# A change to a kernel

A Trainium2 kernel in Tile for eight cores. Each change is traced through the code before it is run; then its result is given, and at the end why.

## The inputs

From the reference program:

~~~python
D_MODEL = 1024
BATCH = 1
SEQ = 512
DEPTH = 2
N_META = 16
MIX_WIDTH = D_MODEL
ATTN_WIDTH = MIX_WIDTH // 2
CONV_WIDTH = MIX_WIDTH - ATTN_WIDTH
HEAD_DIM = 64
N_Q_HEADS = ATTN_WIDTH // HEAD_DIM
N_KV_HEADS = 2
GROUP = N_Q_HEADS // N_KV_HEADS
KV_WIDTH = N_KV_HEADS * HEAD_DIM
CONV_GROUPS = 8
CONV_K = 3
WINDOW = 128
BLOCK = 128
LEAD_PAD = BLOCK - N_META
ROPE_THETA = 500000.0
ROT_DIM = HEAD_DIM // 4
D_FF = 4 * D_MODEL
IN_WIDTH = ATTN_WIDTH + 2 * KV_WIDTH + 3 * CONV_WIDTH
EPS = 1e-6
kernel_name = 'hymba_swa_sink_shortconv_sandwich'
_drawn_inputs = setup_float32
def setup_float32(seed: int = 0) -> dict:
    key = jax.random.key(0)
    ks = jax.random.split(key, 16)
    f32 = jnp.float32
    def nrm(k, shape, scale):
        return jax.random.normal(k, shape, f32) * scale
    def gain(k, shape):
        return 1.0 + 0.05 * jax.random.normal(k, shape, f32)
    return {
        'x': nrm(ks[0], (BATCH, SEQ, D_MODEL), 1.0),
        'meta_tokens': nrm(ks[1], (N_META, D_MODEL), 1.0),
        'mix_pre_g': gain(ks[2], (DEPTH, D_MODEL)),
        'w_in': nrm(ks[3], (DEPTH, D_MODEL, IN_WIDTH), D_MODEL ** -0.5),
        'conv_w': nrm(ks[4], (DEPTH, CONV_K, CONV_WIDTH), CONV_K ** -0.5),
        'sinks': nrm(ks[5], (DEPTH, N_Q_HEADS), 0.5),
        'attn_out_g': gain(ks[6], (DEPTH, ATTN_WIDTH)),
        'conv_out_g': gain(ks[7], (DEPTH, CONV_WIDTH)),
        'w_out': nrm(ks[8], (DEPTH, MIX_WIDTH, D_MODEL), MIX_WIDTH ** -0.5),
        'mix_post_g': gain(ks[9], (DEPTH, D_MODEL)),
        'mlp_pre_g': gain(ks[10], (DEPTH, D_MODEL)),
        'w_up': nrm(ks[11], (DEPTH, D_MODEL, D_FF), D_MODEL ** -0.5),
        'w_down': nrm(ks[12], (DEPTH, D_FF, D_MODEL), D_FF ** -0.5),
        'mlp_post_g': gain(ks[13], (DEPTH, D_MODEL)),
    }
def setup_float32(seed=0):
    import zlib
    import numpy as np
    out = dict(_drawn_inputs(seed))
    spreads = {}
    factors = {'sinks': 8.0}
    for name, (base, spread) in spreads.items():
        noise = np.random.default_rng([zlib.crc32(name.encode()), seed]).standard_normal(out[name].shape)
        drawn = base * np.exp(spread * noise) if base else spread * noise
        out[name] = __import__('jax').numpy.asarray(drawn.astype(out[name].dtype))
    for name, factor in factors.items():
        out[name] = (out[name] * factor).astype(out[name].dtype)
    return out
def setup_inputs():
    return {k: jnp.asarray(v).astype(jnp.bfloat16) for k, v in setup_float32(0).items()}
~~~

## The kernel

This version passes the check below. Parts that the changes do not touch are left out, as marked.

~~~python
import numpy as np
import ml_dtypes
import concourse.bass as bass
from concourse import mybir
BF = mybir.dt.bfloat16
F32 = mybir.dt.float32
A = mybir.ActivationFunctionType
OP = mybir.AluOpType
ALL = ("core_a", "core_b", "hbm")
# ... lines 10 to 19 stand in the diff
def input_shard_spec():
    return {
        "w_up": (None, None, ALL),
        "w_down": (None, ALL, None),
# ... lines 24 to 26 left out
def _consts():
    ident = np.eye(128, dtype=np.float32)
# ... lines 29 to 42 left out
    cb = np.concatenate([ident, rot, mask], axis=1)
    return cb.astype(ml_dtypes.bfloat16), tab.astype(ml_dtypes.bfloat16)
LEAD = 3000
class Plan:
    LAT = {"PE": 190, "DVE": 130, "ACT": 140, "Pool": 150, "SP": 50, "DMA": 300}
    def __init__(self, slots):
        self.ops = []
# ... lines 50 to 57 stand in the diff
    def order(self):
        ops = self.ops
        n = len(ops)
        lastw, readers = {}, {}
# ... lines 62 to 90 left out
        left = {k: len(users[k]) for k in owner}
        free = {t: [0.0] * c for t, c in self.slots.items()}
        nd = [len(d) for d in deps]
        rt = [max([self.t0.get(k, 0) for k in o["r"]], default=0) for o in ops]
# ... lines 95 to 97 left out
        while ready:
            best = None
            for i in ready:
# ... lines 101 to 107 left out
                key = (s, rt[i] if o["eng"] == "DMA" else 0, -cp[i] - o["lead"], i)
# ... lines 109 to 114 left out
            if o["acq"]:
                f = free[o["acq"][0]]
                f.remove(min(f))
            e = s + o["dur"]
            eng_t[o["eng"]] = e
            o["start"], o["end"] = s, e
            out.append(i)
            for j in succ[i]:
                nd[j] -= 1
                rt[j] = max(rt[j], e + o["lat"])
                if nd[j] == 0:
                    ready.add(j)
            for k in set(o["r"]) | set(o["w"]):
                if k in left:
                    left[k] -= 1
                    if left[k] == 0:
                        free[owner[k]].append(e + o["lat"])
        assert len(out) == n
        return [ops[i] for i in out]
    def issue(self):
        for o in self.order():
            if o["fn"] is not None:
# ... lines 137 to 142 stand in the diff
    return 64 + cols * (0.54 if fast else 1.06)
def kernel(tc, ins, outs):
    nc = tc.nc
    x, out = ins["x"], outs[0]
    G8 = [list(range(8))]
    V, S, PE, SP, GP = nc.vector, nc.scalar, nc.tensor, nc.sync, nc.gpsimd
    CW = 128 + 16 + 3 * QB
# ... lines 150 to 154 left out
    with tc.sbuf_pool(name="sb", bufs=1) as sb, tc.sbuf_pool(name="wk", bufs=2) as wk, tc.psum_pool(name="ps", bufs=1) as ps:
        SLOTS = {"mm": 3, "s": 2, "t": 2, "o": 1}
        def psum(tag, shape, dt=F32):
            return ps.tile(shape, dt, name="ps_" + tag, tag=tag, bufs=SLOTS[tag])
        xt = sb.tile([QB, 6, D], BF, name="xt")
        cb = sb.tile([128, CW], BF, name="cb")
        gr = sb.tile([88, 128], BF, name="gr")
        tabt = sb.tile([128, 2 * L], BF, name="tabt")
        tab = tabt[64:80, :]
        snk = sb.tile([QB, 2], BF, name="snk")
        win = [sb.tile([128, 8, 384], BF, name=f"win{l}") for l in range(2)]
# ... lines 166 to 182 stand in the diff
            def win_load(l, eng, p, kv):
                wv = ins["w_in"][l].rearrange("(k p) c -> p k c", p=128)
                o4 = win[l][:].rearrange("p k (n c) -> p k n c", c=64)
                srcs = [(0, p * 64 + 768), (1, kv * 64 + 512), (4, p * 64 + 1792), (5, p * 64), (2, p * 64 + 1280), (3, kv * 64 + 640)]
                return [(lambda n=n, o=o: eng.dma_start(out=o4[:, :, n, :], in_=wv[:, :, bass.ds(o, 64)])) for n, o in srcs]
# ... lines 188 to 194 stand in the diff
            V.memset(onesd[:], 1.0 / D)
            wrm = sb.tile([128, 256], BF, name="wrm")
            GP.memset(wrm[:], 0.0)
            V.memset(gr[64:88, :], 0.0)
            pid = SP.partition_id()
            kvh = pid // 4
            for f in win_load(0, SP, pid, kvh):
                f()
            SP.dma_start(out=tab, in_=tab_d[:, :])
            for n, nm in ((1, "mix_post_g"), (2, "mlp_pre_g"), (3, "mlp_post_g")):
                GP.dma_start(out=gr[n * 16:(n + 1) * 16, :], in_=ins[nm][:, :].rearrange("l (k p) -> (l k) p", p=128))
# ... lines 206 to 228 stand in the diff
            V.memset(bd[64:128, 64:128], 1.0 / 512)
            ones128 = sb.tile([128, 128], BF, name="ones128")
            V.memset(ones128[:], 1.0 / 128)
# ... lines 232 to 255 stand in the diff
                if n == 0:
                    return gT0[:, l * 8:l * 8 + 8]
                return gT[:, (n - 1) * 16 + l * 8:(n - 1) * 16 + l * 8 + 8]
            def bc_d(ap, n):
# ... lines 260 to 266 stand in the diff
            def newp(key, tag, shape, dt=F32):
                E[key] = psum(tag, shape, dt)
                return E[key]
            def send(key_src, key_dst, dst, src, ns, **kw):
                def f():
                    sem = next(sem_it)
                    inc = cc.remote_dma_broadcast_einops(dst, src(), remote_sem=sem, **kw)
                    cc.wait_inc(sem, inc, acquire=[dst])
                P.add("Pool", 60, f, r=[key_src], w=[key_dst + ".q"], lat=400)
                P.add("DMA", ns, None, r=[key_dst + ".q"], w=[key_dst], lat=330)
            def f():
                t = newp("g0p", "t", [128, 16], BF)
                PE.transpose(t[:], gr[0:16, :], ident[0:16, 0:16])
            P.add("PE", 60, f, r=["g0", "cb"], w=["g0p"], acq=("t", "g0p"))
            P.add("DVE", 90, lambda: V.tensor_copy(gT0[:], E["g0p"][:]), r=["g0p"], w=["gT0"])
            def small_setup():
                def f():
                    t = newp("gp", "t", [128, 88], BF)
                    PE.transpose(t[:, 0:86], gr[0:86, :], ident[0:86, 0:86])
                P.add("PE", 60, f, r=["grest", "cb", "g0"], w=["gp"], acq=("t", "gp"))
                P.add("DVE", 130, lambda: V.tensor_copy(gT[:], E["gp"][:, 16:86]), r=["gp"], w=["gT"])
                def f():
                    V.tensor_scalar(snkf[:], snk[:], -1.0, None, op0=OP.mult)
                P.add("DVE", 70, f, r=["grest"], w=["snkf"])
                def f():
                    for l in range(2):
# ... lines 293 to 312 stand in the diff
                        junk = wup[1][0:QB, 0:2, :].rearrange("p a b -> p (a b)")
                        S.activation(junk, xt[:, blk, :], A.Square, scale=1.0 / 32, accum_out=E[f"ss.{c}"][:, b:b + 1])
                    P.add("ACT", 1050, f, r=[f"xt{blk}"], w=[f"ss.{c}{b}"])
                    def f(b=b, blk=blk):
                        tp = newp(f"xp.{blk}", "t", [128, 8, QB], BF)
                        for dc in range(8):
                            PE.transpose(tp[:, dc, :], xt[:, blk, dc * 128:(dc + 1) * 128], ident[0:QB, 0:QB])
                    P.add("PE", 8 * 50, f, r=[f"xt{blk}", "cb"], w=[f"xp.{blk}"], acq=("t", f"xp.{blk}"))
                    def f(b=b, blk=blk):
                        V.tensor_tensor(aT[:, :, blk * QB:(blk + 1) * QB], E[f"xp.{blk}"][:], bc_d(gvec(0, 0), QB), op=OP.mult)
                    P.add("DVE", 802, f, r=[f"xp.{blk}", "gT0"], w=[f"aT.{c}{b}"])
                def f():
                    t = new("rcl", [QB, NB], F32)
                    S.activation(t[:], E[f"ss.{c}"][:], A.Ln, bias=epst[0:QB])
                    t2 = new(f"rc.{c}", [QB, NB], F32)
# ... lines 328 to 357 stand in the diff
                def proj(m, dst):
                    for h in range(2):
                        def f(h=h):
                            if h == 0:
                                newp(f"p.{q}{m}", "mm", [128, T])
                            p = E[f"p.{q}{m}"]
                            for dc in range(4 * h, 4 * h + 4):
                                rhs = aT[:, dc, t0:t0 + T] if l == 0 else hall[c][:, :, dc, :]
                                PE.matmul(p[:], win[l][:, dc, m * 128:(m + 1) * 128], rhs, start=(dc == 0), stop=(dc == 7))
                        P.add("PE", pe(T, 4), f, r=akeys + [f"win{l}{m}"], w=[f"p.{q}{m}"], acq=("mm", f"p.{q}{m}") if h == 0 else None)
                    def f():
                        V.tensor_tensor(dst()[:], E[f"p.{q}{m}"][:], r1(), op=OP.mult)
                    P.add("DVE", dve(T), f, r=[f"p.{q}{m}", f"r1.{q}"], w=[f"m.{q}{m}"])
                def rope(m, dst):
                    def f():
                        cs = new(f"cs{m}.{q}", [128, 2, T])
                        d = dst()[64:80, :]
                        V.tensor_tensor(cs[64:80], d.unsqueeze(1).broadcast_to([16, 2, T]), tab2[:, :, t0:t0 + T], op=OP.mult)
                    P.add("DVE", dve(2 * T, True), f, r=[f"m.{q}{m}", "tab"], w=[f"cs.{q}{m}"])
                    def f():
                        rp = newp(f"ro.{q}{m}", "s", [128, T])
                        cs = E[f"cs{m}.{q}"]
                        PE.matmul(rp[64:80, :], ident[64:80, 64:80], cs[64:80, 0, :], start=True, stop=False)
                        PE.matmul(rp[64:80, :], rotm, cs[64:80, 1, :], start=False, stop=True)
                    P.add("PE", pe(T, 2), f, r=[f"cs.{q}{m}"], w=[f"ro.{q}{m}"], acq=("s", f"ro.{q}{m}"))
                    P.add("ACT", act(T), lambda: S.copy(dst()[64:80, :], E[f"ro.{q}{m}"][64:80, :]), r=[f"ro.{q}{m}"], w=[f"m.{q}{m}"])
                def bkc():
                    return bk[l][:, t0:t0 + T]
                def hq():
                    return E[f"hq.{q}"]
                def cv():
                    return E[f"cv.{q}"]
# ... lines 390 to 401 left out
                proj(1, mk_cv)
                def f():
                    vp = newp(f"vp.{q}", "t", [QB, NB, 64], BF)
# ... lines 405 to 431 stand in the diff
                        sp = newp(f"S.{qb}", "s", [QB, 3 * QB])
                        PE.matmul(sp[:, 0:n], hq()[64:128, b * QB:(b + 1) * QB], bk[l][64:128, k0:k0 + n], start=True, stop=True)
                    P.add("PE", pe(n), f, r=kk + [f"m.{q}2"], w=[f"S.{qb}"], acq=("s", f"S.{qb}"))
                    def f(c0=c0, n=n, qb=qb, sc=sc):
                        nm = new(f"nm.{qb}", [QB, 1], F32, bufs=6)
                        V.tensor_tensor_reduce(sc[:, c0:3 * QB], E[f"S.{qb}"][:, 0:n], maskt[:, c0:3 * QB], -0.125, snkf[:, l:l + 1], OP.add, OP.min, nm[:])
                    P.add("DVE", 130 + n * 1.06, f, r=[f"S.{qb}", "cb", "snkf"], w=[sk, f"nm.{qb}"])
                    def f(c0=c0, qb=qb, sc=sc):
                        pt = new(f"pt.{qb}", [QB, 3 * QB + 1], bufs=6)
                        sm = new(f"sm.{qb}", [QB, 1], F32, bufs=6)
                        S.activation(pt[:, c0:], sc[:, c0:], A.Exp, bias=E[f"nm.{qb}"][:], scale=-1.0, accum_out=sm[:])
# ... lines 443 to 449 left out
                    def f(nk=nk, qb=qb):
                        tp = newp(f"tp.{qb}", "t", [QB, 3, QB])
                        for k in range(3 - nk, 3):
                            PE.matmul(tp[:, k, :], E[f"pt.{qb}"][:, k * QB:(k + 1) * QB], E[f"dr.{qb}"][:], start=True, stop=True)
                    P.add("PE", pe(QB, nk), f, r=[f"pt.{qb}", f"dr.{qb}"], w=[f"tp.{qb}"], acq=("t", f"tp.{qb}"))
                    def f(nk=nk, qb=qb):
                        pT = new(f"pT.{qb}", [QB, 3, QB], bufs=6)
# ... lines 457 to 466 stand in the diff
                def f():
                    sem = next(sem_it)
# ... lines 469 to 476 stand in the diff
                    S.activation(sq[:], z(), A.Square)
                P.add("ACT", act(8 * W), f, r=[zkey], w=[f"sqz.{q}"])
                last = gx is None
                if not last:
                    def f():
                        t = new(f"zgg.{q}", [128, 8, W], F32)
                        V.tensor_tensor(t[:], z(), bc_d(gg[:, gxi, :], W), op=OP.mult)
                    P.add("DVE", dve(8 * W), f, r=[zkey, "gg"], w=[f"zgg.{q}"])
                def f():
                    t = new(f"zg.{q}", [128, 8, W], F32)
                    V.tensor_tensor(t[:], z(), bc_d(gvec(gn, l), W), op=OP.mult)
# ... lines 488 to 502 left out
                def f():
                    t = new(f"rz.{q}", [128, W], F32)
                    S.activation(t[:], E[f"rzl.{q}"][:], A.Exp, scale=-0.5)
                P.add("ACT", 121, f, r=[f"rzl.{q}"], w=[f"rz.{q}"])
                if last:
                    P.add("DVE", dve(8 * W), lambda: V.tensor_tensor(E[f"zg.{q}"][:], E[f"zg.{q}"][:], bc_t(E[f"rz.{q}"][:], W), op=OP.mult),
                          r=[f"rz.{q}"], w=[f"zg.{q}"])
                    def f():
                        hb = new(f"hb.{q}", [128, 8, W])
                        V.tensor_tensor(hb[:], E[f"zg.{q}"][:], hres[c][:], op=OP.add)
                    P.add("DVE", dve(8 * W), f, r=[f"zg.{q}", f"hres{c}"], w=[f"hb.{q}"])
                    return
                P.add("DVE", dve(8 * W), lambda: V.tensor_tensor(E[f"zgg.{q}"][:], E[f"zgg.{q}"][:], bc_t(E[f"rz.{q}"][:], W), op=OP.mult),
                      r=[f"rz.{q}"], w=[f"zgg.{q}"])
                def f():
# ... lines 518 to 524 stand in the diff
                def f():
                    sq = new(f"sqh.{q}", [128, 8, W])
                    S.activation(sq[:], hres[c][:], A.Square)
                P.add("ACT", act(8 * W), f, r=[f"hres{c}"], w=[f"sqh.{q}"])
                def f():
                    st = newp(f"hs.{q}", "t", [128, W])
                    for dc in range(8):
# ... lines 532 to 537 stand in the diff
                    sq = new(f"sqy.{q}", [128, 8, W])
                    S.activation(sq[:], y[:], A.Square)
                P.add("ACT", act(8 * W), f, r=[f"ally.{q}"], w=[f"sqy.{q}"])
                def f():
                    t = new(f"yg.{q}", [128, 8, W])
                    V.tensor_tensor(t[:], y[:], bc_d(gT[:, 48 + l * 8:56 + l * 8], W), op=OP.mult)
                P.add("DVE", dve(8 * W, True), f, r=[f"ally.{q}", "gT"], w=[f"yg.{q}"])
                def f():
                    st = newp(f"ys.{q}", "t", [128, W])
                    for r in range(8):
                        PE.matmul(st[:], bd[:], E[f"sqy.{q}"][:, r, :], start=(r == 0), stop=(r == 7))
                P.add("PE", pe(W, 8), f, r=[f"sqy.{q}"], w=[f"ys.{q}"], acq=("t", f"ys.{q}"))
                def f():
                    t = new(f"ryl.{q}", [128, W], F32)
                    S.activation(t[:], E[f"ys.{q}"][:], A.Ln, bias=epst[:])
                P.add("ACT", 172, f, r=[f"ys.{q}"], w=[f"ryl.{q}"])
                def f():
                    t = new(f"ry.{q}", [128, W], F32)
                    S.activation(t[:], E[f"ryl.{q}"][:], A.Exp, scale=-0.5)
                P.add("ACT", 121, f, r=[f"ryl.{q}"], w=[f"ry.{q}"])
                def f():
                    t = new(f"yn.{q}", [128, 8, W])
                    V.tensor_tensor(t[:], E[f"yg.{q}"][:], bc_t(E[f"ry.{q}"][:], W), op=OP.mult)
# ... lines 561 to 571 left out
                def f():
                    e1 = new(f"e1.{q}", [128, W], F32)
                    V.tensor_scalar(e1[:], E[f"hs.z{q}"][:], EPS, None, op0=OP.add)
                    V.scalar_tensor_tensor(epse[c][:], e1[:], EPS, e1[:], op0=OP.mult, op1=OP.mult)
                P.add("DVE", 330, f, r=[f"hs.z{q}"], w=[f"epse{c}"])
# ... lines 577 to 582 stand in the diff
                        def f(m=m, h=h):
                            if h == 0:
                                newp(f"u.{q}{m}", "mm", [128, T])
                            p = E[f"u.{q}{m}"]
                            for dc in range(4 * h, 4 * h + 4):
# ... lines 588 to 594 stand in the diff
                        u2 = new(f"u2{m}.{q}", [128, T])
                        V.tensor_tensor(u2[:], E[f"rl.{q}{m}"][:], E[f"rl.{q}{m}"][:], op=OP.mult)
                    P.add("DVE", dve(T, True), f, r=[f"rl.{q}{m}"], w=[f"u2.{q}{m}"])
                for dc in range(8):
                    def f(dc=dc):
# ... lines 600 to 604 left out
                    def f(dc=dc):
# ... lines 606 to 610 left out
                        else:
                            E[f"mark.f{q}{dc}"] = V.tensor_copy(fb[:, :, dc % 4, :], E[f"d.{q}{dc}"][:])
                    P.add("ACT" if dc % 2 else "DVE", act(T) if dc % 2 else dve(T), f, r=[f"d.{q}{dc}"], w=[f"fb.{q}{dc}"] + ([] if dc % 2 else [f"mark.f{q}{dc}"]))
                for h in range(2):
                    def f(h=h):
                        sem = next(sem_it)
# ... lines 617 to 634 stand in the diff
                        S.activation(t[:], E[f"hs.f{q}"][:], A.Ln, bias=epst[:])
                    P.add("ACT", 172, f, r=[f"hs.f{q}"], w=[f"r1l.{q}"])
                    def f():
# ... lines 638 to 644 stand in the diff
                    tp = newp(f"ft.{q}", "t", [W, D], BF)
                    for dc in range(8):
                        PE.transpose(tp[:, dc * 128:(dc + 1) * 128], E[f"hb.f{q}"][:, dc, :], ident)
                P.add("PE", pe(128, 8), f, r=[f"hb.f{q}", "cb"], w=[f"ft.{q}"], acq=("t", f"ft.{q}"))
                def f():
                    ot = new(f"ot.{q}", [W, D], bufs=1)
                    V.tensor_copy(ot[:, 0:512], E[f"ft.{q}"][:, 0:512])
                P.add("DVE", dve(512), f, r=[f"ft.{q}"], w=[f"ot.{q}0"])
                P.add("ACT", act(512), lambda: S.copy(E[f"ot.{q}"][:, 512:], E[f"ft.{q}"][:, 512:]), r=[f"ft.{q}", f"ot.{q}0"], w=[f"ot.{q}1"])
                def f():
                    sem = next(sem_it)
# ... lines 656 to 668 stand in the diff
                    def f(fn=fn):
                        d = fn()
                        if mark is not None:
                            tc.add_manual_dep(d.ins, E[mark].ins.name, SYNC, reason="paced load")
                    kk = key if isinstance(key, str) else key[n]
# ... lines 674 to 689 left out
            P.ready_at("wup0", 25000)
            P.add("DMA", 3200, None, r=["wup_start"], w=["wup_end"])
            P.ready_at("wup_start", 20500)
# ... lines 693 to 703 stand in the diff
                    if l == 0 and c == 1:
                        load(["win10", "win10", "win12", "win12", "win11", "win11"], "mark.y01", win_load(1, SP, pid, kvh), 728)
# ... lines 706 to 711 stand in the diff
                        load("wup1", "mark.z01", p_wup(1), 1589)
# ... lines 713 to 720 stand in the diff
~~~

## The check

Each version is built for the chip and then run in the instruction-level simulator with its race detector on. The run must end, and the outputs must be finite and agree with the reference within bounds. A version can fail by a data race, a semaphore race, a deadlock, NaN or inf, wrong values, a read of memory that it has not written, or a refusal by the build. The simulator fills memory that was never written with NaN and refuses most reads of bytes that still belong to an earlier tile. Tile gives a tile its slot at its first write; tiles of one tag take their slots in the order in which the code first writes them, while other ready work may be reordered; a deadlock over slots is found when the kernel is built.

## Change 1, to the kernel above

~~~diff
--- before.py
+++ after.py
@@ -10,10 +10,12 @@
 L = 528
 NMETA = 16
 QB = 88
-NC = 2
-T = L // NC
-W = T // 8
-NB = T // QB
+TS = [264, 264]
+NC = len(TS)
+T0 = [sum(TS[:c]) for c in range(NC)]
+B0 = [t // QB for t in T0]
+NBS = [t // QB for t in TS]
+WS = [t // 8 for t in TS]
 D = 1024
 EPS = 1e-6
 THETA = 500000.0
@@ -50,8 +52,9 @@
         self.slots = slots
         self.t0 = {}
         self.lead = 0
+        self.grp = None
     def add(self, eng, dur, fn, r=(), w=(), acq=None, lat=None):
-        self.ops.append(dict(eng=eng, dur=dur, fn=fn, r=list(r), w=list(w), acq=acq, lead=self.lead,
+        self.ops.append(dict(eng=eng, dur=dur, fn=fn, r=list(r), w=list(w), acq=acq, lead=self.lead, grp=self.grp,
                              lat=self.LAT[eng] if lat is None else lat))
     def ready_at(self, key, t):
         self.t0[key] = t
@@ -137,6 +140,8 @@
                 o["fn"]()
 def pe(cols, n=1):
     return n * max(28, cols * 0.512)
+def pool(cols):
+    return 60 + cols * 2.2
 def act(cols):
     return 50 + cols * 0.84
 def dve(cols, fast=False):
@@ -166,17 +171,18 @@
         wout = [sb.tile([128, 8, D], BF, name=f"wout{l}") for l in range(2)]
         wup = [sb.tile([128, 8, 512], BF, name=f"wup{l}") for l in range(2)]
         wdn = [sb.tile([128, 4, D], BF, name=f"wdn{l}") for l in range(2)]
-        xo = wdn[1][0:W].rearrange("p (a c) d -> p a c d", a=2)
+        xo = wdn[1][0:max(WS)]
         def shared(n, shape, dt=BF):
             return sb.tile(shape, dt, name=n)
-        ally = [[shared(f"ally{l}{c}", [128, 8, W]) for c in range(NC)] for l in range(2)]
-        hall = [shared(f"hall{c}", [128, 8, 8, W]) for c in range(NC)]
-        r1all = [shared(f"r1all{c}", [128, 8, W], F32) for c in range(NC)]
-        frec = [[shared(f"frec{c}{q}", [128, 8, 4, W]) for q in range(2)] for c in range(NC)]
+        ally = [[shared(f"ally{l}{c}", [128, 8, WS[c]]) for c in range(NC)] for l in range(2)]
+        hall = [shared(f"hall{c}", [128, 8, 8, WS[c]]) for c in range(NC)]
+        r1all = [shared(f"r1all{c}", [128, 8, WS[c]], F32) for c in range(NC)]
+        frec = [[shared(f"frec{c}{q}", [128, 8, 4, WS[c]]) for q in range(2)] for c in range(NC)]
+        FSTEP = 64 if NC < 3 else 32
         fint = shared("fint", [128, 8, D])
-        fin = [fint[64 * c:64 * c + W] for c in range(NC)]
+        fin = [fint[FSTEP * c:FSTEP * c + WS[c]] for c in range(NC)]
         every = [t[:] for t in sum(ally, []) + hall + r1all + sum(frec, [])] + fin
-        with tc.collective(replica_groups=G8, shared_outs=every, sems=22) as cc, tc.manual_schedule():
+        with tc.collective(replica_groups=G8, shared_outs=every, sems=11 * NC) as cc, tc.manual_schedule():
             P = Plan(SLOTS)
             E = {}
             sem_it = iter(cc.sems)
@@ -188,7 +194,7 @@
             SP.dma_start(out=xt[0:16, 0, :], in_=ins["meta_tokens"][:, :])
             SP.dma_start(out=xt[16:QB, 0, :], in_=x[0, 0:72, :])
             SP.dma_start(out=gr[0:16, :], in_=ins["mix_pre_g"][:, :].rearrange("l (k p) -> (l k) p", p=128))
-            SP.dma_start(out=xt[:, 1:3, :], in_=x[0, 72:248, :].rearrange("(b p) d -> p b d", p=QB))
+            SP.dma_start(out=xt[:, 1:NBS[0], :], in_=x[0, 72:NBS[0] * QB - 16, :].rearrange("(b p) d -> p b d", p=QB))
             S.dma_start(out=cb[:], in_=cb_d[:, :])
             S.preload_act_table_set("natural_log_exp_and_others")
             onesd = sb.tile([128, 128], BF, name="onesd")
@@ -206,23 +212,23 @@
             GP.dma_start(out=gr[64:80, 0:64], in_=ins["conv_out_g"][:, :].rearrange("l (k p) -> (l k) p", p=64))
             GP.dma_start(out=gr[64:80, 64:128], in_=ins["attn_out_g"][:, :].rearrange("l (k p) -> (l k) p", p=64))
             GP.dma_start(out=gr[80:86, 0:64], in_=ins["conv_w"][:, :, :].rearrange("l k c -> (l k) c"))
+            gpid = GP.partition_id()
+            sel = (gpid + 7) // 8
+            GP.dma_start(out=xo[0:16, bass.ds(sel * 3, 1), :], in_=ins["meta_tokens"][:, :].unsqueeze(1))
+            lo = ((gpid + 7) % 8) * WS[0] + WS[0] - 16
+            GP.dma_start(out=xo[0:16, bass.ds(3 - sel * 3, 1), :], in_=x[0, bass.ds(lo, 16), :].unsqueeze(1))
+            GP.dma_start(out=xo[16:WS[0], 0, :], in_=x[0, bass.ds(gpid * WS[0], WS[0] - 16), :])
+            for c in range(1, NC):
+                GP.dma_start(out=xo[0:WS[c], c, :], in_=x[0, bass.ds(gpid * WS[c] + (T0[c] - 16), WS[c]), :])
             GP.dma_start(out=snk[:], in_=ins["sinks"][:, :].rearrange("l o -> o l").broadcast_to([QB, 2]))
-            SP.dma_start(out=xt[:, 3:6, :], in_=x[0, 248:512, :].rearrange("(b p) d -> p b d", p=QB))
-            sel = (pid + 7) // 8
-            SP.dma_start(out=xo[0:16, bass.ds(sel, 1), 0, :], in_=ins["meta_tokens"][:, :].unsqueeze(1))
-            lo = ((pid + 7) % 8) * W + 17
-            SP.dma_start(out=xo[0:16, bass.ds(1 - sel, 1), 0, :], in_=x[0, bass.ds(lo, 16), :].unsqueeze(1))
-            SP.dma_start(out=xo[16:W, 0, 0, :], in_=x[0, bass.ds(pid * W, W - 16), :])
-            for c in range(1, NC):
-                SP.dma_start(out=xo[:, 0, c, :], in_=x[0, bass.ds(pid * W + (c * T - 16), W), :])
+            n0 = NBS[0]
+            SP.dma_start(out=xt[:, n0:6, :], in_=x[0, n0 * QB - 16:512, :].rearrange("(b p) d -> p b d", p=QB))
             ident = cb[:, 0:128]
             rotm = cb[64:80, 128:144]
             maskt = cb[0:QB, 144:144 + 3 * QB]
             tab2 = tab.rearrange("p (a l) -> p a l", a=2)
             epst = sb.tile([128, 1], F32, name="epst")
             V.memset(epst[:], EPS)
-            onesf = sb.tile([QB, 128], F32, name="onesf")
-            V.memset(onesf[:], 1.0)
             bd = sb.tile([128, 128], BF, name="bd")
             V.memset(bd[:], 0.0)
             V.memset(bd[0:64, 0:64], 1.0 / 512)
@@ -232,24 +238,24 @@
             gT0 = sb.tile([128, 16], BF, name="gT0")
             gT = sb.tile([128, 70], BF, name="gT")
             gg = sb.tile([128, 3, 8], F32, name="gg")
-            cwd = sb.tile([64, 6, 64], BF, name="cwd")
+            cwf = sb.tile([64, 6], F32, name="cwf")
             snkf = sb.tile([QB, 2], F32, name="snkf")
             NSS = 3
             ssb = [[sb.tile([QB, 3 * QB + 1], F32, name=f"ssb{l}{i}") for i in range(NSS)] for l in range(2)]
-            hres = [sb.tile([128, 8, W], F32, name=f"hres{c}") for c in range(NC)]
-            hg = [sb.tile([128, 8, W], F32, name=f"hg{c}") for c in range(NC)]
+            hres = [sb.tile([128, 8, WS[c]], F32, name=f"hres{c}") for c in range(NC)]
+            hg = [sb.tile([128, 8, WS[c]], F32, name=f"hg{c}") for c in range(NC)]
             bk = [sb.tile([128, L], BF, name=f"bk{l}") for l in range(2)]
             vtok = [sb.tile([QB, 6, 64], BF, name=f"vtok{l}") for l in range(2)]
             uc = [sb.tile([64, L + 2], BF, name=f"uc{l}") for l in range(2)]
             for l in range(2):
                 GP.memset(uc[l][:, 0:2], 0.0)
-            yT = [sb.tile([128, 8, W], BF, name=f"yT{c}") for c in range(NC)]
-            epse = [sb.tile([128, W], BF, name=f"epse{c}") for c in range(NC)]
+            yT = [sb.tile([128, 8, WS[c]], BF, name=f"yT{c}") for c in range(NC)]
+            epse = [sb.tile([128, WS[c]], BF, name=f"epse{c}") for c in range(NC)]
             aT = sb.tile([128, 8, L], BF, name="aT")
             for k, t in (("xt0", 3500), ("xt1", 4500), ("xt2", 4500), ("xt3", 11000), ("xt4", 11000), ("xt5", 11000), ("cb", 2600),
                          ("g0", 3500), ("grest", 12000), ("xo", 14000), ("tab", 9500), ("win00", 6500), ("win02", 8000), ("win01", 9500)):
                 P.ready_at(k, t)
-            wps = psum("o", [128, T])
+            wps = psum("o", [128, 256])
             for n in range(14):
                 PE.matmul(wps[:, 0:256], onesd[:], wrm[:], start=True, stop=True)
             def gvec(n, l):
@@ -260,7 +266,7 @@
                 return ap.unsqueeze(2).broadcast_to([128, 8, n])
             def bc_t(ap, n):
                 return ap.unsqueeze(1).broadcast_to([128, 8, n])
-            def new(key, shape, dt=BF, bufs=2, tag=None):
+            def new(key, shape, dt=BF, bufs=NC, tag=None):
                 nm = tag or key.split(".")[0]
                 E[key] = wk.tile(shape, dt, name=nm, tag=nm, bufs=bufs)
                 return E[key]
@@ -293,20 +299,16 @@
                         for i in range(NSS):
                             GP.tensor_copy(ssb[l][i][:, 3 * QB:3 * QB + 1], snkf[:, l:l + 1])
                 P.add("Pool", 700, f, r=["snkf"], w=[f"sc{l}{i}" for l in range(2) for i in range(NSS)])
-                def f():
-                    cwf = new("cwf", [64, 6], F32, bufs=1)
-                    GP.tensor_copy(cwf[:], gT[0:64, 64:70])
-                    for k in range(6):
-                        GP.tensor_scalar(cwd[:, k, :], ident[0:64, 0:64], cwf[:, k:k + 1], None, op0=OP.mult)
-                P.add("Pool", 1500, f, r=["gT", "cb"], w=["cwd"])
+                P.add("Pool", 130, lambda: GP.tensor_copy(cwf[:], gT[0:64, 64:70]), r=["gT"], w=["cwf"])
                 def f():
                     GP.tensor_tensor(gg[:, 0, :], gvec(1, 0), gvec(2, 0), op=OP.mult)
                     GP.tensor_tensor(gg[:, 1, :], gvec(3, 0), gvec(0, 1), op=OP.mult)
                     GP.tensor_tensor(gg[:, 2, :], gvec(1, 1), gvec(2, 1), op=OP.mult)
                 P.add("Pool", 300, f, r=["gT", "gT0"], w=["gg"])
             def x_stage(c):
+                T, W, NB = TS[c], WS[c], NBS[c]
                 for b in range(NB):
-                    blk = c * NB + b
+                    blk = B0[c] + b
                     def f(b=b, blk=blk):
                         if b == 0:
                             new(f"ss.{c}", [QB, NB], F32)
@@ -328,30 +330,34 @@
                     S.activation(t2[:], t[:], A.Exp, scale=-0.5)
                 P.add("ACT", 430, f, r=[f"ss.{c}{b}" for b in range(NB)], w=[f"rc.{c}"])
                 def f():
-                    for b in range(NB):
-                        dg = new(f"dg.{c}{b}", [QB, QB], F32, bufs=6)
-                        V.tensor_scalar(dg[:], ident[0:QB, 0:QB], E[f"rc.{c}"][:, b:b + 1], None, op0=OP.mult)
-                P.add("DVE", 175 * NB, f, r=[f"rc.{c}", "cb"], w=[f"dg.{c}"])
+                    hi = new(f"rhi.{c}", [QB, NB])
+                    V.tensor_copy(hi[:], E[f"rc.{c}"][:])
+                    lo = new(f"rlo.{c}", [QB, NB])
+                    V.tensor_tensor(lo[:], E[f"rc.{c}"][:], hi[:], op=OP.subtract)
+                P.add("DVE", 270, f, r=[f"rc.{c}"], w=[f"rhl.{c}"])
                 def f():
                     rp = newp(f"rp.{c}", "s", [128, T])
                     for b in range(NB):
-                        PE.matmul(rp[:, b * QB:(b + 1) * QB], onesf[:], E[f"dg.{c}{b}"][:], start=True, stop=True)
-                P.add("PE", 190 * NB, f, r=[f"dg.{c}"], w=[f"rp.{c}"], acq=("s", f"rp.{c}"))
+                        for n, t in enumerate((E[f"rhi.{c}"], E[f"rlo.{c}"])):
+                            PE.matmul(rp[:, b * QB:(b + 1) * QB], t[:, b:b + 1].broadcast_to([QB, 128]), ident[0:QB, 0:QB], start=(n == 0), stop=(n == 1))
+                P.add("PE", 45 * 2 * NB, f, r=[f"rhl.{c}", "cb"], w=[f"rp.{c}"], acq=("s", f"rp.{c}"))
                 def f():
                     r = new(f"r1row.{c}", [128, T], F32)
                     S.copy(r[:], E[f"rp.{c}"][:])
                 P.add("ACT", act(T), f, r=[f"rp.{c}"], w=[f"r1.0{c}"])
             def own_stage(c):
+                T, W, NB = TS[c], WS[c], NBS[c]
                 def f():
                     tp = newp(f"op.{c}", "t", [128, 8, W + W % 2], BF)
                     for dc in range(8):
-                        PE.transpose(tp[:, dc, 0:W], xo[:, 0, c, dc * 128:(dc + 1) * 128], ident[0:W, 0:W])
+                        PE.transpose(tp[:, dc, 0:W], xo[0:W, c, dc * 128:(dc + 1) * 128], ident[0:W, 0:W])
                 P.add("PE", 8 * 30, f, r=["xo", "cb"], w=[f"op.{c}"], acq=("t", f"op.{c}"))
                 P.add("ACT", act(8 * W), lambda: S.copy(hres[c][:], E[f"op.{c}"][:, :, 0:W]), r=[f"op.{c}"], w=[f"hres{c}", "xo_done" + str(c)])
                 P.add("Pool", 700, lambda: GP.tensor_tensor(hg[c][:], hres[c][:], bc_d(gvec(2, 0), W), op=OP.mult), r=[f"hres{c}", "gT"], w=[f"hg{c}"])
             def mix_stage(l, c):
                 q = f"{l}{c}"
-                t0 = c * T
+                T, W, NB = TS[c], WS[c], NBS[c]
+                t0 = T0[c]
                 def r1():
                     return E[f"r1row.{c}"][:] if l == 0 else r1all[c][:].rearrange("p r w -> p (r w)")
                 akeys = [f"aT.{c}{b}" for b in range(NB)] if l == 0 else [f"hall{c}"]
@@ -405,27 +411,38 @@
                     for b in range(NB):
                         PE.transpose(vp[:, b, :], cv()[64:128, b * QB:(b + 1) * QB], ident[64:128, 64:128])
                 P.add("PE", 45 * NB, f, r=[f"m.{q}1", "cb"], w=[f"vp.{q}"], acq=("t", f"vp.{q}"))
-                P.add("ACT", act(64 * NB), lambda: S.copy(vtok[l][:, c * NB:(c + 1) * NB, :], E[f"vp.{q}"][:]), r=[f"vp.{q}"], w=[f"vtok.{q}"])
-                P.add("Pool", 640, lambda: GP.tensor_tensor(uc[l][:, 2 + t0:2 + t0 + T], hq()[0:64, :], cv()[0:64, :], op=OP.mult),
+                P.add("ACT", act(64 * NB), lambda: S.copy(vtok[l][:, B0[c]:B0[c] + NB, :], E[f"vp.{q}"][:]), r=[f"vp.{q}"], w=[f"vtok.{q}"])
+                P.add("Pool", pool(T), lambda: GP.tensor_tensor(uc[l][:, 2 + t0:2 + t0 + T], hq()[0:64, :], cv()[0:64, :], op=OP.mult),
                       r=[f"m.{q}1", f"m.{q}2"], w=[f"uc.{q}"])
-                def f():
-                    o = newp(f"o.{q}", "o", [128, T])
-                    for k in range(3):
-                        PE.matmul(o[0:64, :], cwd[:, l * 3 + k, :], uc[l][:, t0 + k:t0 + k + T], start=(k == 0), stop=(k == 2))
-                P.add("PE", pe(T, 3), f, r=[f"uc.{l}{cc_}" for cc_ in range(c + 1)] + ["cwd"], w=[f"o.{q}", f"oc.{q}"], acq=("o", f"o.{q}"))
+                def tap(k):
+                    return cwf[0:64, l * 3 + k:l * 3 + k + 1]
+                uk = [f"uc.{l}{c2}" for c2 in range(max(0, c - 1), c + 1)]
+                def f():
+                    a = new(f"ca.{q}", [64, T])
+                    S.activation(a[:], uc[l][:, t0:t0 + T], A.Copy, scale=tap(0))
+                P.add("ACT", act(T), f, r=uk + ["cwf"], w=[f"ca.{q}"])
+                def f():
+                    a = new(f"cb.{q}", [64, T])
+                    V.scalar_tensor_tensor(a[:], uc[l][:, t0 + 1:t0 + 1 + T], tap(1), E[f"ca.{q}"][:], op0=OP.mult, op1=OP.add)
+                P.add("DVE", 130 + T * 1.06, f, r=uk + [f"ca.{q}", "cwf"], w=[f"cb.{q}"])
+                def f():
+                    a = new(f"cc.{q}", [64, T])
+                    V.scalar_tensor_tensor(a[:], uc[l][:, t0 + 2:t0 + 2 + T], tap(2), E[f"cb.{q}"][:], op0=OP.mult, op1=OP.add)
+                P.add("DVE", 130 + T * 1.06, f, r=uk + [f"cb.{q}", "cwf"], w=[f"cc.{q}"])
                 def yflat():
                     return yT[c][:].rearrange("p r w -> p (r w)")
-                P.add("DVE", dve(T), lambda: V.tensor_tensor(yflat()[0:64, :], E[f"o.{q}"][0:64, :], bkc()[0:64, :], op=OP.mult),
-                      r=[f"oc.{q}", f"o.{q}", f"m.{q}0"], w=[f"yT{c}c"])
+                P.add("Pool", pool(T), lambda: GP.tensor_tensor(yflat()[0:64, :], E[f"cc.{q}"][:], bkc()[0:64, :], op=OP.mult),
+                      r=[f"cc.{q}", f"m.{q}0"], w=[f"yT{c}c"])
                 for b in range(NB):
-                    i = c * NB + b
+                    i = B0[c] + b
                     nk = min(i + 1, 3)
                     k0 = (i + 1 - nk) * QB
                     c0 = (3 - nk) * QB
                     n = nk * QB
                     qb = f"{q}{b}"
-                    kk = [f"m.{l}{cc_}0" for cc_ in range(k0 // T, c + 1)]
-                    vk = [f"vtok.{l}{cc_}" for cc_ in range(k0 // T, c + 1)]
+                    cs_ = [c2 for c2 in range(c + 1) if T0[c2] + TS[c2] > k0]
+                    kk = [f"m.{l}{c2}0" for c2 in cs_]
+                    vk = [f"vtok.{l}{c2}" for c2 in cs_]
                     sc = ssb[l][i % NSS]
                     sk = f"sc{l}{i % NSS}"
                     def f(b=b, k0=k0, n=n, qb=qb):
@@ -457,10 +474,12 @@
                         S.copy(pT[:, 3 - nk:, :], E[f"tp.{qb}"][:, 3 - nk:, :])
                     P.add("ACT", act(n), f, r=[f"tp.{qb}"], w=[f"pT.{qb}"])
                     def f(b=b, i=i, nk=nk, qb=qb):
+                        if b == 0:
+                            newp(f"o.{q}", "o", [128, T])
                         o = E[f"o.{q}"]
                         for k in range(3 - nk, 3):
                             PE.matmul(o[64:128, b * QB:(b + 1) * QB], vtok[l][:, i - 2 + k, :], E[f"pT.{qb}"][:, k, :], start=(k == 3 - nk), stop=(k == 2))
-                    P.add("PE", pe(QB, nk), f, r=vk + [f"pT.{qb}"], w=[f"o.{q}", f"oa.{qb}"])
+                    P.add("PE", pe(QB, nk), f, r=vk + [f"pT.{qb}"], w=[f"o.{q}", f"oa.{qb}"], acq=("o", f"o.{q}") if b == 0 else None)
                 def f():
                     E[f"mark.y{q}"] = S.copy(yflat()[64:128, :], E[f"o.{q}"][64:128, :])
                 P.add("ACT", act(T), f, r=[f"oa.{q}{b}" for b in range(NB)] + [f"o.{q}"], w=[f"yT{c}a", f"mark.y{q}"])
@@ -469,8 +488,9 @@
                     inc = cc.remote_dma_broadcast_einops(ally[l][c][:], yT[c][:], remote_sem=sem, rearrange="R p S c -> S p R c")
                     cc.wait_inc(sem, inc, acquire=[ally[l][c][:]])
                 P.add("Pool", 60, f, r=[f"yT{c}a", f"yT{c}c"], w=[f"ally.{q}q"], lat=400)
-                P.add("DMA", 190, None, r=[f"ally.{q}q"], w=[f"ally.{q}"], lat=330)
+                P.add("DMA", 6 * W, None, r=[f"ally.{q}q"], w=[f"ally.{q}"], lat=330)
             def post_norm(name, l, c, zkey, z, gn, gxi, gx, eps_key):
+                T, W, NB = TS[c], WS[c], NBS[c]
                 q = f"{name}{l}{c}"
                 def f():
                     sq = new(f"sqz.{q}", [128, 8, W])
@@ -518,7 +538,7 @@
                     hb = new(f"hb.{q}", [128, 8, W])
                     E[f"mark.{q}"] = V.tensor_tensor(hb[:], E[f"zgg.{q}"][:], hg[c][:], op=OP.add)
                 P.add("DVE", dve(8 * W), f, r=[f"zgg.{q}", f"hg{c}"], w=[f"hb.{q}", f"mark.{q}"])
-                send(f"hb.{q}", f"hall{c}", hall[c][:], lambda: E[f"hb.{q}"][:], 1502, repeat="R p k c -> S p R k c")
+                send(f"hb.{q}", f"hall{c}", hall[c][:], lambda: E[f"hb.{q}"][:], 46 * W, repeat="R p k c -> S p R k c")
                 e, eng, dd = ("DVE", V, dve(8 * W)) if name == "f" else ("Pool", GP, 700)
                 P.add(e, dd, lambda: eng.tensor_tensor(E[f"zg.{q}"][:], E[f"zg.{q}"][:], bc_t(E[f"rz.{q}"][:], W), op=OP.mult), r=[f"rz.{q}"], w=[f"zg.{q}"])
                 P.add(e, dd, lambda: eng.tensor_tensor(hres[c][:], hres[c][:], E[f"zg.{q}"][:], op=OP.add), r=[f"zg.{q}"], w=[f"hres{c}"])
@@ -532,6 +552,7 @@
                         PE.matmul(st[:], onesd[:], E[f"sqh.{q}"][:, dc, :], start=(dc == 0), stop=(dc == 7))
                 P.add("PE", pe(W, 8), f, r=[f"sqh.{q}"], w=[f"hs.{q}"], acq=("t", f"hs.{q}"))
             def out_stage(l, c):
+                T, W, NB = TS[c], WS[c], NBS[c]
                 q = f"{l}{c}"
                 y = ally[l][c]
                 def f():
@@ -577,6 +598,7 @@
                 if l == 0:
                     P.add("Pool", 700, lambda: GP.tensor_tensor(hg[c][:], hres[c][:], bc_d(gvec(0, 1), W), op=OP.mult), r=[f"hres{c}"], w=[f"hg{c}"])
             def mlp_stage(l, c):
+                T, W, NB = TS[c], WS[c], NBS[c]
                 q = f"{l}{c}"
                 for m in range(4):
                     for h in range(2):
@@ -588,7 +610,7 @@
                                 PE.matmul(p[:], wup[l][:, dc, m * 128:(m + 1) * 128], hall[c][:, :, dc, :], start=(dc == 0), stop=(dc == 7))
                         P.add("PE", pe(T, 4), f, r=[f"hall{c}", f"wup{l}"], w=[f"u.{q}{m}"], acq=("mm", f"u.{q}{m}") if h == 0 else None)
                     def f(m=m):
-                        rl = new(f"rl.{q}{m}", [128, T], bufs=8)
+                        rl = new(f"rl.{q}{m}", [128, T], bufs=4)
                         S.activation(rl[:], E[f"u.{q}{m}"][:], A.Relu)
                     P.add("ACT", act(T), f, r=[f"u.{q}{m}"], w=[f"rl.{q}{m}"])
                     def f(m=m):
@@ -617,18 +639,27 @@
                         inc = cc.remote_dma_broadcast_einops(frec[c][h][:], E[f"fb{h}.{q}"][:], remote_sem=sem, rearrange="R p S k c -> S p R k c")
                         cc.wait_inc(sem, inc, acquire=[frec[c][h][:]])
                     P.add("Pool", 60, f, r=[f"fb.{q}{dc}" for dc in range(4 * h, 4 * h + 4)], w=[f"frec{c}{h}.q"], lat=400)
-                    P.add("DMA", 751, None, r=[f"frec{c}{h}.q"], w=[f"frec{c}{h}"], lat=330)
+                    P.add("DMA", 23 * W, None, r=[f"frec{c}{h}.q"], w=[f"frec{c}{h}"], lat=330)
             def red_stage(l, c):
+                T, W, NB = TS[c], WS[c], NBS[c]
                 q = f"{l}{c}"
                 for h in range(2):
+                    fr = frec[c][h]
+                    def f(h=h, fr=fr):
+                        t = new(f"fa{h}.{q}", [128, 4, 4, W])
+                        V.tensor_tensor(t[:], fr[:, 0:4], fr[:, 4:8], op=OP.add)
+                    P.add("DVE", dve(16 * W, True), f, r=[f"frec{c}{h}"], w=[f"fa.{q}{h}"])
+                    def f(h=h):
+                        t, a = new(f"fc{h}.{q}", [128, 2, 4, W]), E[f"fa{h}.{q}"]
+                        V.tensor_tensor(t[:], a[:, 0:2], a[:, 2:4], op=OP.add)
+                    P.add("DVE", dve(8 * W, True), f, r=[f"fa.{q}{h}"], w=[f"fc.{q}{h}"])
                     def f(h=h):
                         if h == 0:
-                            newp(f"f.{q}", "mm", [128, 8, W])
-                        ff = E[f"f.{q}"][:, 4 * h:4 * h + 4, :].rearrange("p k w -> p (k w)")
-                        for r in range(8):
-                            PE.matmul(ff, ident, frec[c][h][:, r].rearrange("p k w -> p (k w)"), start=(r == 0), stop=(r == 7))
-                    P.add("PE", pe(4 * W, 8), f, r=[f"frec{c}{h}", "cb"], w=[f"f.{q}"], acq=("mm", f"f.{q}") if h == 0 else None)
-                post_norm("f", l, c, f"f.{q}", lambda: E[f"f.{q}"][:], 3, 1, gvec(0, 1) if l == 0 else None, f"epse{c}")
+                            new(f"ff.{q}", [128, 8, W], F32)
+                        a = E[f"fc{h}.{q}"]
+                        V.tensor_tensor(E[f"ff.{q}"][:, 4 * h:4 * h + 4], a[:, 0], a[:, 1], op=OP.add)
+                    P.add("DVE", dve(4 * W), f, r=[f"fc.{q}{h}"] + ([f"f.{q}"] if h else []), w=[f"f.{q}"])
+                post_norm("f", l, c, f"f.{q}", lambda: E[f"ff.{q}"][:], 3, 1, gvec(0, 1) if l == 0 else None, f"epse{c}")
                 if l == 0:
                     def f():
                         t = new(f"r1l.{q}", [128, W], F32)
@@ -638,7 +669,7 @@
                         t = new(f"r1o.{q}", [128, W], F32)
                         S.activation(t[:], E[f"r1l.{q}"][:], A.Exp, scale=-0.5)
                     P.add("ACT", 121, f, r=[f"r1l.{q}"], w=[f"r1o.{q}"])
-                    send(f"r1o.{q}", f"r1.1{c}", r1all[c][:], lambda: E[f"r1o.{q}"][:], 375, repeat="R p c -> S p R c")
+                    send(f"r1o.{q}", f"r1.1{c}", r1all[c][:], lambda: E[f"r1o.{q}"][:], 12 * W, repeat="R p c -> S p R c")
                     P.add("Pool", 700, lambda: GP.tensor_tensor(hg[c][:], hres[c][:], bc_d(gvec(2, 1), W), op=OP.mult), r=[f"hres{c}"], w=[f"hg{c}"])
                     return
                 def f():
@@ -656,13 +687,13 @@
                     inc = cc.remote_dma_broadcast_einops(fin[c], E[f"ot.{q}"][:], remote_sem=sem, repeat="R p f -> S p R f")
                     cc.wait_inc(sem, inc, acquire=[fin[c]])
                 P.add("Pool", 60, f, r=[f"ot.{q}0", f"ot.{q}1"], w=[f"fin{c}.q"], lat=400)
-                P.add("DMA", 1502, None, r=[f"fin{c}.q"], w=[f"fin{c}"], lat=330)
+                P.add("DMA", 46 * W, None, r=[f"fin{c}.q"], w=[f"fin{c}"], lat=330)
                 def f():
                     if c == 0:
                         SP.dma_start(out=out[0, 0:W - 16, :], in_=fin[0][16:W, 0, :])
                         SP.dma_start(out=out[0, W - 16:T - 16, :].rearrange("(r p) d -> p r d", p=W), in_=fin[0][:, 1:, :])
                     else:
-                        SP.dma_start(out=out[0, c * T - 16:(c + 1) * T - 16, :].rearrange("(r p) d -> p r d", p=W), in_=fin[c])
+                        SP.dma_start(out=out[0, T0[c] - 16:T0[c] + T - 16, :].rearrange("(r p) d -> p r d", p=W), in_=fin[c])
                 P.add("SP", 400, f, r=[f"fin{c}"], w=[f"out{c}"])
             def load(key, mark, pieces, ns):
                 for n, fn in enumerate(pieces):
@@ -693,11 +724,14 @@
             small_setup()
             for c in range(NC):
                 P.lead = LEAD * (NC - 1 - c)
+                P.grp = ('x_stage', 0, c)
                 x_stage(c)
+                P.grp = ('own_stage', 0, c)
                 own_stage(c)
             for l in range(2):
                 for c in range(NC):
                     P.lead = LEAD * (NC - 1 - c)
+                    P.grp = ('mix_stage', l, c)
                     mix_stage(l, c)
                     if l == 0 and c == 0:
                         load("wdn0", "mark.y00", p_wdn(0), 1589)
@@ -706,6 +740,7 @@
                         load("wout10", "mark.y01", p_wout(1, 0), 1589)
                 for c in range(NC):
                     P.lead = LEAD * (NC - 1 - c)
+                    P.grp = ('out_stage', l, c)
                     out_stage(l, c)
                     if l == 0 and c == 1:
                         load("wout11", "mark.z01", p_wout(1, 1), 1589)
@@ -713,8 +748,10 @@
                         load("wdn1", "mark.z01", p_wdn(1), 1589)
                 for c in range(NC):
                     P.lead = LEAD * (NC - 1 - c)
+                    P.grp = ('mlp_stage', l, c)
                     mlp_stage(l, c)
                 for c in range(NC):
                     P.lead = LEAD * (NC - 1 - c)
+                    P.grp = ('red_stage', l, c)
                     red_stage(l, c)
             P.issue()
~~~

### Trace

1. Hunks in order.
- Constants: `TS=[264,264]`, so `NC=2`, `T0=[0,264]`, `B0=[3,3]`, `NBS=[3,3]` and `WS=[33,33]` as printed. The globals `T`, `W`, `NB` go.
- Plan: a `grp` field.
- `pool(cols)`: a cost.
- `xo` is now `wdn[1][0:33]`, shape [33,4,1024]; shared shapes by `WS[c]`; `sems=11*NC`.
- x loads by `NBS`; xo loads move from SP to GP; `onesf` goes.
- `cwd` becomes `cwf`; `wps` is [128,256]; `new` defaults to `bufs=NC`.
- x_stage: `dg` is replaced by `rhi`/`rlo` and bf16 matmuls into tag "s".
- own_stage: indexing of `xo`.
- mix_stage: convolution moves from PE to ACT, DVE and Pool; tag "o" is first written by attention.
- mlp: `rl` bufs 8 to 4.
- red_stage: PE sum in "mm" becomes DVE adds `fa`, `fc`, `ff`.
- Remaining hunks: durations, the output store's rows by `T0[c]`, `P.grp`, and per-stage `T, W, NB`.

2. Constants. Does `B0 = [t // QB for t in T0]` equal 3 for both chunks, as step 1 says? T0 is [0,264], so B0 is [0,3]; step 1 was wrong there. Blocks are 0..2 for c=0 and 3..5 for c=1, as `c*NB+b` gave. Each stage that uses `T`, `W` or `NB` in printed lines now opens with `T, W, NB = TS[c], WS[c], NBS[c]`, and the closures capture those per call. Left-out lines inside the stages see the same locals; lines 674 to 703 are not printed.

3. xo loads. Old flat index was `sel*2`, new is `sel*3`. For core 0, `sel=(0+7)//8=0`: meta goes to slot 0 and the spare x rows to slot `3-0=3`. For core 1, `sel=1`: meta goes to slot 3 and x rows to slot 0. For core 7, `(7+7)//8=1`, the same. Only slots 0 and 1 are read.
   - `lo` for core 1 is 0*33+17=17, which is position 33 less 16, correct. Core 0 gives 7*33+17=248, and 248+16=264 is inside 512.
   - `xo[16:33,0]` takes 17 rows from `gpid*33`; core 7 ends at 248.
   - c=1: `gpid*33+248`, core 7 ends at 231+248+33=512, exactly the end.
   - The register is GP's own: `gpid = GP.partition_id()`, and GP issues these DMAs, so no SP register crosses engines. Source and destination are both bf16, a plain DMA. The two runtime slots may look overlapping, which costs waits and leaves different bytes.
   - The later `wdn1` load overwrites slots 0, 1 and 3 of the same tile, which Tile tracks. Its pacing mark is unchanged.

4. xt loads: `xt[:,1:3]` from 72 to 3*88-16=248, then `xt[:,3:6]` from 248 to 512. These are the previous ranges.

5. Broadcast of the norm factor. `hi` is bf16 of `rc`, `lo` is the rest in bf16. The stationary is `t[:, b:b+1].broadcast_to([QB,128])`, [88,128] with step 0; the moving operand is `ident[0:88,0:88]`. Output [128,88] column n is sum over k of t[k]*ident[k,n] = t[n]. That matches the old ones-by-diagonal product.
   - Both operands are bf16 and start at partition 0. Is step 0 legal on weights? The Trainium skill's TensorE page puts the fast weight load's column step between -1,023 and 1,024, which includes 0.
   - Flags: for each b, start on hi and stop on lo, back to back. A start clears bits over the bank but no earlier group is still open, since b=0 closes before b=1 opens. [128,264] fp32 is 1056 bytes, inside one bank.
   - `rhl` depends on `rc`, and the matmul reads `rhl` and `cb`. Writers precede readers.

6. Convolution. `cwf` is written on Pool from `gT[0:64,64:70]`: gr rows 80..85 land at transpose columns 80..85, and gT drops 16, giving 64..69. Tap index `l*3+k` matches "(l k)".
   - ACT reads `uc[l][:, t0:t0+264]`, DVE +1 and +2. For c=0 columns 0..265: 0 and 1 come from the memset, 2..265 from `uc.l0`. For c=1 columns 264..529, where 264 and 265 belong to `uc.l0`; `uk` lists both chunks. The tile has 530 columns. No unwritten byte.
   - Operands: `uc`, `cwf`, `ca`, `cb`, `cc` all start at partition 0, so the different-quadrant hang described on the VectorE page does not arise. The ACT scale is a [64,1] fp32 pointer, which ScalarE takes.
   - Name clash? `new("cb.00")` uses tag "cb" in `wk`; the identity is "cb" in `sb`. Plan keys "cb.00" and "cb" differ, and Python's `cc` object is not rebound.
   - Pool multiplies `cc` by `bkc()[0:64,:]`, both SBUF, into `yT[c]` 0..63. The broadcast reads `yT{c}a` and `yT{c}c`, so both halves precede it. For l=1 the overwrite of `yT` is the same tracked write after a send, with Pool in place of DVE.

7. PSUM tag "o", one slot. The b=0 attention op calls `newp` and owns `acq`; b=1,2 also write key `o.q`. Would b=1 run before b=0? All three write the same key, and second halves such as `u.{q}{m}` with h=1 rest on the same write-order; the building of deps is left out. Users are three matmul ops and one copy; the printed `left` count frees the slot after them, so the next `newp` is emitted after the copy. While "o" is held, other work needs "s", "t" or "mm", none of which waits for a second "o". Rows 0..63 are unwritten, and the copy reads `[64:128, :]` only. Matmul groups run closed, one b at a time.

8. `rl` with four slots. Plan does not model `wk` slots, so can a fifth `rl` be emitted with no earlier `u2` emitted? One m costs PE 2*4*135=1080 ns, ACT 272 and DVE about 207. While ACT keeps pace with PE, five outstanding needs DVE behind by about 4 µs. DVE ops seen are each near 1 µs or less, and selection starts from earliest start `s`. `u2` needs only its own `rl`. No cycle follows from printed lines, though this is the place where a slot wait could appear.

9. Reduction. `frec[c][h]` is [128,8,4,33]. `fa` adds ranks 0..3 to 4..7, [128,4,4,33]; `fc` halves to [128,2,4,33]; `ff[:,4h:4h+4]` takes [128,4,33] in fp32. Three free dims at most, contiguous and mergeable, which fits the three-pattern tensor_tensor layout. All eight ranks are summed once. Middle sums are bf16, two extra roundings near 2^-9, comparable to the rounding of `fb`.
   - h=1 reads `f.q`, so `new("ff")` has run; post_norm reads `f.q` after h=1.
   - Reuse of `frec` in layer 1: a peer's second write needs `hall` from every core, and `hb` needs `ff`, which needs `fa` of both halves. The chain still closes after the last read.
   - Emptied "mm" users remove a holder, no wait is orphaned.

10. Space. Added bytes: fa 4224, fc 2112, ff 2112, convolution 3168, small ones 128. Removed: dg 2112, rl 2112, onesf 512, cwd 768. Growth is about 6 KiB. Printed tiles come to roughly 190 KiB against 208, though some `wk` tiles are left out.

11. Weighing. No certain fault was found. The riskiest new access is the tap read at `uc[:,264:266]` for c=1, closed by `uk` listing `uc.l0`; next is the `rl` depth, closed by the PE rate. Residual risk lies in bf16 sums against unknown bounds and in slot order. The forecast is a pass.

Verdict before the run: it passes the check (chance of passing: 83 in 100).

### Result

The version was refused by the build.

~~~text
ValueError: Not enough space for pool "wk" with 57.5 kb per partition, max_allocated=0 in MemoryType.SB. There was 52.6875 kb per partition left
Pool allocated at kernel.py:190
~~~

## Trying a fix

The message's 57.5 kb is the whole of pool "wk"; 52.6875 kb was left beside "sb". The excess is 4.8125 kb, 4928 bytes per partition. Step 10 recounted the growth but took the left-out tiles to fit. `new` makes the part of a key before the dot its tag, so `fa0` and `fa1` hold two slots each of 1056 bytes, 4224 together, and `fc0` and `fc1` hold 2112 before padding. These sums in `red_stage` set it off, with `ff` and the convolution tiles. A repair must free 4928 bytes without a slot wait across reordered ops. Doing one half's three adds in one DVE op lets one `fa` slot serve all, with the second add in place: 5280 bytes go. Merely setting `bufs=1` on separate ops could deadlock.

~~~diff
--- before.py
+++ after.py
@@ -647,17 +647,11 @@
                     fr = frec[c][h]
                     def f(h=h, fr=fr):
-                        t = new(f"fa{h}.{q}", [128, 4, 4, W])
-                        V.tensor_tensor(t[:], fr[:, 0:4], fr[:, 4:8], op=OP.add)
-                    P.add("DVE", dve(16 * W, True), f, r=[f"frec{c}{h}"], w=[f"fa.{q}{h}"])
-                    def f(h=h):
-                        t, a = new(f"fc{h}.{q}", [128, 2, 4, W]), E[f"fa{h}.{q}"]
-                        V.tensor_tensor(t[:], a[:, 0:2], a[:, 2:4], op=OP.add)
-                    P.add("DVE", dve(8 * W, True), f, r=[f"fa.{q}{h}"], w=[f"fc.{q}{h}"])
-                    def f(h=h):
+                        a = new(f"fa.{q}{h}", [128, 4, 4, W], bufs=1)
+                        V.tensor_tensor(a[:], fr[:, 0:4], fr[:, 4:8], op=OP.add)
+                        V.tensor_tensor(a[:, 0:2], a[:, 0:2], a[:, 2:4], op=OP.add)
                         if h == 0:
                             new(f"ff.{q}", [128, 8, W], F32)
-                        a = E[f"fc{h}.{q}"]
                         V.tensor_tensor(E[f"ff.{q}"][:, 4 * h:4 * h + 4], a[:, 0], a[:, 1], op=OP.add)
-                    P.add("DVE", dve(4 * W), f, r=[f"fc.{q}{h}"] + ([f"f.{q}"] if h else []), w=[f"f.{q}"])
+                    P.add("DVE", dve(16 * W, True) + dve(8 * W, True) + dve(4 * W), f, r=[f"frec{c}{h}"] + ([f"f.{q}"] if h else []), w=[f"f.{q}"])
                 post_norm("f", l, c, f"f.{q}", lambda: E[f"ff.{q}"][:], 3, 1, gvec(0, 1) if l == 0 else None, f"epse{c}")
                 if l == 0:
~~~

At least 5280 bytes leave "wk" against 4928 needed, so the pool should fit with about 350 bytes over. The single `fa` slot is written and last read inside one DVE op, so its reuse waits only on earlier work of the same queue. The in-place add reads and writes identical addresses. Plan's order may shift, and the build never reached slots or values, so the four `rl` slots, the step-0 weights and the bf16 sums remain risks. Chance of passing: 77 in 100.

The patched version passed the check.

The run confirms that the freed bytes are enough, and the check found no second fault; nothing ran on a chip. The patch cures the shortage without undoing the move off PSUM. It gives up planning the three adds separately, and the `fc` tiles. By the printed lines, `cb` and `cc` could also be computed in place in `ca`, for further room; no run tested that.

## Why change 1 failed

The rule that decides the case is in the message: the pool must fit the remaining space. Before the change the rank sum stood in a PSUM tile of tag "mm" and took no work-pool bytes. With slots padded to 32 bytes, "wk" grows 7584 bytes and "sb" shrinks 1248, a net 6336. By that sum the kernel before the change had only 1408 bytes spare.

On a chip. The build refuses this version, so no program exists and nothing reaches a chip.

The trace in hindsight. Step 10 went wrong. Its growth, "about 6 KiB", is right, but "Printed tiles come to roughly 190 KiB against 208" is about 10 KiB too low and no sum stands behind it: the printed tiles come to about 200 KiB.

The printed "sb" tiles add to about 155 KiB: weights 76 KiB (`win`, `wout`, `wup`, `wdn`), the shared buffers about 37, `xt` 12, `aT` 8.25 and the rest. That leaves about 53 of the 208 KiB the SBUF page gives.

The "wk" tiles with printed shapes come to about 45 KiB. The `frec` send fixes `fb0` and `fb1` at [128,8,4,33], 8.25 KiB over two slots each (the default of `new`; the lines that create them are left out), which already passes the limit. `hq` and `cv` must hold [128,T] too, about 2 KiB more. The total passes 208 KiB, so step 11's "No certain fault was found" rested on an unmade sum. The byte counts of the growth leave out the padding of 528-byte slots to 544, which adds only 96 bytes to the net.

Step 2 itself corrected step 1's `B0`, but its remark that lines 674 to 703 are not printed is too wide: some of them stand in the listing. Step 8 named the four `rl` slots as the place where a slot wait could appear; the patched version keeps them and passed.

To carry over. When a change adds or enlarges SBUF tiles, as in moving sums out of PSUM, add up every SBUF pool in bytes, tag by tag times slots, taking unprinted shapes from the sends that use them. A correct growth figure decides nothing without the room that was left.
